# A change to a kernel

A Trainium2 kernel in Tile. Each change is traced through the code before it is run; then its result is given, and at the end why.

## The inputs

From the reference program:

~~~python
D_MODEL = 1024
BATCH = 1
SEQ = 256
DEPTH = 2
N_EVEN = (DEPTH + 1) // 2
N_ODD = DEPTH // 2
A_QK_DIM = 64
A_V_DIM = 2 * A_QK_DIM
A_WIDTH = D_MODEL // 2
A_HEADS = A_WIDTH // A_V_DIM
ROPE_DIM = A_QK_DIM // 4
ROPE_THETA = 500000.0
Q_BLOCK = 128
B_WIDTH = D_MODEL // 2
B_HEADS = 8
B_HEAD_DIM = B_WIDTH // B_HEADS
CONV_WIDTH = 4
LRU_C = 8.0
IN_WIDTH = 3 * A_WIDTH + 2 * B_WIDTH
POOL_WINDOWS = (2, 4, 8, 16)
POOL_GROUPS = len(POOL_WINDOWS)
POOL_GROUP_DIM = D_MODEL // POOL_GROUPS
FFN_DIM = 2816
N_EXPERTS = 8
TOP_K = 2
EXPERT_DIM = 3584
NORM_EPS = 1e-6
SUBLN_EPS = 1e-5
kernel_name = "hybrid_diffattn_rglru_pool_moe"
~~~

The reference program's inputs, by name, type and shape:

~~~text
x: float32 [1, 256, 1024]
ln_mix_even: float32 [1, 1024]
w_in_even: float32 [1, 1024, 2560]
lam_q1: float32 [1, 64]
lam_k1: float32 [1, 64]
lam_q2: float32 [1, 64]
lam_k2: float32 [1, 64]
subln_g: float32 [1, 128]
conv_w: float32 [1, 4, 512]
conv_b: float32 [1, 512]
rg_wa: float32 [1, 8, 64, 64]
rg_ba: float32 [1, 8, 64]
rg_wx: float32 [1, 8, 64, 64]
rg_bx: float32 [1, 8, 64]
rg_lam: float32 [1, 512]
w_out_even: float32 [1, 1024, 1024]
ln_ffn_even: float32 [1, 1024]
ffn_wg: float32 [1, 1024, 2816]
ffn_wu: float32 [1, 1024, 2816]
ffn_wd: float32 [1, 2816, 1024]
ln_mix_odd: float32 [1, 1024]
pool_w: float32 [1, 4, 256, 256]
pool_scale: float32 [1, 1024]
ln_ffn_odd: float32 [1, 1024]
router_w: float32 [1, 1024, 8]
moe_wg: float32 [1, 8, 1024, 3584]
moe_wu: float32 [1, 8, 1024, 3584]
moe_wd: float32 [1, 8, 3584, 1024]
final_g: float32 [1024]
~~~

## The kernel

This version passes the check below. Parts that the changes do not touch are left out, as marked.

~~~python
import math
from contextlib import ExitStack
import numpy as np
import concourse.bass as bass
import concourse.tile as tile
from concourse import mybir
from concourse._compat import with_exitstack
F32 = mybir.dt.float32
F32R = mybir.dt.float32r
BF16 = mybir.dt.bfloat16
I32 = mybir.dt.int32
U32 = mybir.dt.uint32
AF = mybir.ActivationFunctionType
OP = mybir.AluOpType
AX = mybir.AxisListType
P = 128
S = 256
D = 1024
KD = D // P
NT = S // P
W = 2048
H = 4
FFN = 2816
FC = FFN // 256
E = 8
ED = 3584
EC = ED // 256
WINDOWS = (2, 4, 8, 16)
# ... lines 29 to 34 stand in the diff
LAM_INIT = 0.8 - 0.6 * math.exp(-0.3 * 0)
C_MASK, C_TRI, C_ONE, C_IOTA, C_ROPE, C_BAND = 0, 128, 256, 384, 512, 576
NB = 3 * 4 * P
C_END = C_BAND + NB
Q_LNE, Q_LNF, Q_LNO, Q_LNR, Q_SUB, Q_CW, Q_CB, Q_BA, Q_BX, Q_LAM = 0, 8, 16, 24, 32, 33, 49, 53, 57, 61
Q_ID = 65
Q_END = Q_ID + P
R_FG, R_PS, R_LQ = 0, D, 2 * D
R_END = 2 * D + 256
@with_exitstack
def hybrid_kernel(ctx, tc, x, cst, prm, row, gate, rtr, w_in, w_out, w_gu, w_dn, w_pool, m_gu, m_dn, out):
    nc = tc.nc
    act, dve, pool, pe, sp = nc.scalar, nc.vector, nc.gpsimd, nc.tensor, nc.sync
    ctx.enter_context(tc.manual_schedule())
    keep = ctx.enter_context(tc.tile_pool(name="keep", bufs=1))
    raws = ctx.enter_context(tc.tile_pool(name="raws", bufs=RA))
    halves = ctx.enter_context(tc.tile_pool(name="halves", bufs=HB))
    ps = ctx.enter_context(tc.tile_pool(name="ps", bufs=1, space=bass.MemoryType.PSUM))
    def bank(tag, name):
        return ps.tile([P, 512], F32, tag=tag, name=name, bufs={"acc": 4, "gu": 3, "tp": 1}[tag])
    h = keep.tile([P, NT, D], F32, name="h")
    cs = keep.tile([P, C_BAND], F32, name="cs")
    pr = keep.tile([P, Q_END], F32, name="pr")
    act.dma_start(pr, prm)
    sp.dma_start(h[:, :, 0:512], x.rearrange("(t p) d -> p t d", p=P)[:, :, 0:512])
    ident = pr[:, Q_ID:Q_ID + P]
    junk = keep.tile([P, D // 2], BF16, name="junk")
    warm = keep.tile([P, 2], F32, name="warm")
    pool.memset(warm, 0.0)
    dve.memset(junk, 0.0)
    act.activation(warm, warm, AF.Copy)
    def keep_warm(n, src):
        b = bank("gu", "warm")
        for _ in range(n):
            pe.matmul(b[:, 0:src.shape[-1]], src[:, 0:P], src, start=True, stop=True)
    keep_warm(WARM[2], junk)
    order = [("in", w_in[i]) for i in range(10)]
    order += [("out", w_out[i]) for i in range(4)]
    for c in range(FC + 1):
        if c < FC:
            order += [("gu", w_gu[2 * c]), ("gu", w_gu[2 * c + 1])]
        if c > 0:
            order += [("dn", w_dn[c - 1])]
    order += [("pool", w_pool[0])]
    for n in range(E * EC + 1):
        if n < E * EC:
            order += [("mgu", m_gu[2 * n]), ("mgu", m_gu[2 * n + 1])]
# ... lines 82 to 103 stand in the diff
                s_ = slice(a * W // cut, (a + 1) * W // cut)
# ... lines 105 to 120 stand in the diff
    def run_quarters(parts, splits, jobs, eng):
        for q, mms in enumerate(parts):
            for job in jobs.get(q, ()):
                job()
            for piece, a in splits.get(q, ()):
                split_half(piece, a, eng)
            for job in jobs.get(q + 0.5, ()):
                job()
            for dst, l, r, start, stop in mms:
                l, r = (v_() if callable(v_) else v_ for v_ in (l, r))
                pe.matmul(dst, l, r, start=start, stop=stop)
    def run_piece(products, jobs=None, when=(0, 2), eng=None):
        i = at["piece"]
        at["piece"] += 1
# ... lines 135 to 148 stand in the diff
        if scale is None:
            act.activation(dh, src, AF.Copy)
            dve.tensor_sub(dl, src, dh.bitcast(F32))
        else:
            act.activation(dh, src, AF.Copy, scale=scale)
            dve.scalar_tensor_tensor(dl, src, scale, dh.bitcast(F32), op0=OP.mult, op1=OP.subtract)
    nwt = keep.tile([P, 2, 8], F32, name="nwt")
    def rstd_steps(dst, v_):
        t_ = nwt[:, 1, 0:v_.shape[-1]]
        return [lambda: dve.tensor_scalar(dst.bitcast(I32), v_.bitcast(I32), -0.5, float(0x5F1FFFF9), op0=OP.mult, op1=OP.add),
                lambda: dve.scalar_tensor_tensor(t_, dst, -0.703952253, dst, op0=OP.mult, op1=OP.mult),
                lambda: dve.tensor_mul(t_, t_, v_),
                lambda: dve.scalar_tensor_tensor(dst, t_, 0.703952253 * 2.38924456, dst, op0=OP.add, op1=OP.mult),
# ... lines 162 to 165 left out
    ssq = keep.tile([P, NT, 2], F32, name="ssq")
    rs = keep.tile([P, NT], F32, name="rs")
    idb = keep.tile([P, P], BF16, name="idb")
    def squares(j, ts=range(NT), src=h):
        for t in ts:
            act.activation(junk, src[:, t, j * 512:(j + 1) * 512], AF.Square, scale=1.0 / 32, accum_out=ssq[:, t, j:j + 1])
    def rs_steps():
        v_ = nwt[:, 0, 0:NT]
        return [lambda: dve.scalar_tensor_tensor(v_, ssq[:, :, 0], 1e-6, ssq[:, :, 1], op0=OP.add, op1=OP.add)] + rstd_steps(rs, v_)
# ... lines 175 to 177 left out
    def new_xt(name):
        return [keep.tile([P, KD, S], F32R, tag="x" + p, name=name + p, bufs=2) for p in "hl"]
    def transpose_pair(kk):
        b = bank("gu", f"xt{kk}").rearrange("p (k s) -> p k s", k=2)
        for k2 in range(2):
            for t in range(NT):
                k = 2 * kk + k2
                pe.transpose(b[:, k2, t * P:(t + 1) * P], h[:, t, k * P:(k + 1) * P], ident)
        return b
    def halve_pair(kk, b, dst, gain, between=None):
        ks = [(2 * kk + k2, b[:, k2, :]) for k2 in range(2)]
        for k, src in ks:
            act.activation(dst[0][:, k, :], src, AF.Copy, scale=gain[:, k:k + 1])
        for k, src in ks:
            dve.scalar_tensor_tensor(dst[1][:, k, :], src, gain[:, k:k + 1], dst[0][:, k, :].bitcast(F32),
                                     op0=OP.mult, op1=OP.subtract)
            for step in (between or ())[:3]:
                step()
            if between:
                del between[:3]
    rsr = keep.tile([P, S], F32, name="rsr")
    def rs_row_a(p):
        rows_["dg"] = p.tile([P, NT, P], F32, tag="dg", name="dg", bufs=1)
        for t in range(NT):
            dve.tensor_scalar(rows_["dg"][:, t, :], ident, rs[:, t:t + 1], None, op0=OP.mult)
    def rs_row_b():
        b = bank("tp", "rsr")
        for t in range(NT):
            pe.matmul(b[:, t * P:(t + 1) * P], cs[:, C_ONE:C_ONE + P], rows_["dg"][:, t, :], start=True, stop=True)
        act.activation(rsr, b[:, 0:S], AF.Copy)
    load_to(2)
    rows_ = {}
    with tc.tile_pool(name="mix", bufs=1) as mx:
        load_to(3)
        lq = mx.tile([P, 256], F32, name="lq")
        sp.dma_start(lq, row[:, R_LQ:R_END].to_broadcast([P, 256]))
        load_to(4)
        sp.dma_start(cs, cst[:, 0:C_BAND])
        gw = mx.tile([P, 4, 2, P], F32, name="gw")
        sp.dma_start(gw, gate)
        load_to(RA)
# ... lines 219 to 221 left out
        bs = [transpose_pair(kk) for kk in range(2)]
        for kk in range(2):
            halve_pair(kk, bs[kk], xt, lne)
        split_half(0, 0)
        def rest_of_x():
            bs = [transpose_pair(kk) for kk in range(2, 4)]
            split_half(0, 1, dve)
            squares(0)
            for kk in range(2):
                halve_pair(kk + 2, bs[kk], xt, lne)
            split_half(1, 0)
            squares(1)
            split_half(1, 1)
# ... lines 235 to 237 left out
        xb = mx.tile([P, 4, S + 4], F32, name="xb")
# ... lines 239 to 250 left out
        def prepare_more():
            act.activation(z, z, AF.Exp, scale=-1.0)
# ... lines 253 to 268 left out
        def prepare_c():
            pool.tensor_tensor(lv[:, 4:5], lv[:, 3:4], lv[:, 2:3], op=OP.subtract)
            pool.tensor_scalar(nlam, lv[:, 4:5], -LAM_INIT, None, op0=OP.add)
            pool.tensor_scalar(gs8, pr[:, Q_SUB:Q_SUB + 1], 1.0 - LAM_INIT, None, op0=OP.mult)
            pool.tensor_copy(idb, ident)
# ... lines 274 to 278 left out
        def channels(b):
            return P, lambda w: [(b[:, c, :], w(KD * c + k)[u], xt[t_][:, k, :], k == 0 and i == 0, k == KD - 1 and i == 2)
                                 for c in range(2) for i, (u, t_) in enumerate(PARTS) for k in range(KD)]
        def first_channels(bs):
            return P, lambda w: [(bs[c][:, 0:S], w(2 * k + c)[u], xt[t_][:, k, :], k == 0 and i == 0, k == KD - 1 and i == 2)
                                 for k4 in range(2) for i, (u, t_) in enumerate(PARTS) for c in range(2)
                                 for k in range(4 * k4, 4 * k4 + 4)]
        def tokens(bs, a):
            return 512, lambda w: [(bs[t], xt[t_][:, 4 * a + k, t * P:(t + 1) * P], w(k)[u], 4 * a + k == 0 and i == 0,
                                    4 * a + k == KD - 1 and i == 2)
                                   for k in range(4) for i, (u, t_) in enumerate(PARTS) for t in range(NT)]
        def ch_bank(nm):
            return bank("acc", nm).rearrange("p (c s) -> p c s", c=2)
        cv = mx.tile([P, 4, S], F32, name="cv")
        qk = mx.tile([P, NT, 2, 512], F32, name="qk")
        v = mx.tile([P, NT, 512], F32, name="v")
        qkT = [mx.tile([P, H, S], F32, name=f"{n}T") for n in "qk"]
        def xb_out(ch, b):
            dve.tensor_tensor(xb[:, ch, 4:], b, rsr, op=OP.mult)
        def conv(ch):
            act.activation(cv[:, ch, :], xb[:, ch, 4:], AF.Identity, bias=pr[:, Q_CB + ch:Q_CB + ch + 1],
                           scale=pr[:, Q_CW + 12 + ch:Q_CW + 13 + ch])
            for j in range(3):
                i = Q_CW + j * 4 + ch
                dve.scalar_tensor_tensor(cv[:, ch, :], xb[:, ch, 1 + j:1 + j + S], pr[:, i:i + 1], cv[:, ch, :],
                                         op0=OP.mult, op1=OP.add)
        ri = mx.tile([P, 2, 4, S], F32, name="ri")
        gbank = {}
        def gates_a(g, cc):
            b = gbank[g, cc] = bank("gu", f"g{g}{cc}").rearrange("p (c s) -> p c s", c=2)
# ... lines 309 to 316 left out
        la = mx.tile([P, 4, S], F32, name="la")
        th = mx.tile([P, 4, S], F32, name="th")
        a2, rec = ri[:, 0], th
        fl = "p c s -> p (c s)"
        def lru_a():
            for ch in range(4):
                act.activation(la[:, ch, :], ri[:, 0, ch, :], AF.Exp, scale=nsp[:, ch:ch + 1])
                act.activation(th[:, ch, :], ri[:, 0, ch, :], AF.Tanh, scale=psp[:, ch:ch + 1])
# ... lines 325 to 334 left out
        def qk_out(bs, a, t):
            act.activation(qk[:, t, a, :], bs[t], AF.Copy, scale=rs[:, t:t + 1])
        def v_out(bs, t):
            act.activation(v[:, t, :], bs[t], AF.Copy, scale=rs[:, t:t + 1])
        def rope(t, a):
# ... lines 340 to 342 left out
            co = cs[:, r0:r0 + 16].rearrange("p (o c) -> p o c", o=1).to_broadcast([P, 8, 16])
            dve.tensor_tensor(r_[:, 0], q8, co, op=OP.mult)
            for half in range(2):
                sn = cs[:, r0 + 16 + 8 * half:r0 + 24 + 8 * half].rearrange("p (o c) -> p o c", o=1).to_broadcast([P, 8, 8])
# ... lines 347 to 349 left out
        def qkT_a(a, hp):
            b = qb[a, hp] = bank("gu", f"qkT{a}{hp}").rearrange("p (h s) -> p h s", h=2)
            for h2 in range(2):
                for t in range(NT):
                    hd = 2 * hp + h2
                    pe.transpose(b[:, h2, t * P:(t + 1) * P], qk[:, t, a, hd * P:(hd + 1) * P], ident)
# ... lines 356 to 362 left out
        def scores_a(g):
            t, h0, hs = GROUPS[g]
            nk = (t + 1) * P
            bb = sb[g] = [bank("gu" if g == 1 else "acc", f"sc{t}{h0}{m}") for m in range(2)]
# ... lines 367 to 372 left out
        def scores_b(g):
            t, h0, hs = GROUPS[g]
            for m in range(2):
                gs = slice(4 * m + h0, 4 * m + h0 + hs)
                dve.tensor_reduce(mxs[:, t, gs], sb[g][m].rearrange("p (h s) -> p h s", h=hs), axis=AX.X, op=OP.max)
            for m in range(2):
                gs = slice(4 * m + h0, 4 * m + h0 + hs)
                dve.tensor_scalar(nmx[:, t, gs], mxs[:, t, gs], -0.125, None, op0=OP.mult)
        def scores_c(g):
            t, h0, hs = GROUPS[g]
            nk = (t + 1) * P
            for i in range(hs):
                e = es[t, h0 + i] = mx.tile([P, 2, S], F32, name="ex", bufs=4)
                for m in range(2):
                    c = 4 * m + h0 + i
                    act.activation(e[:, m, 0:nk], sb[g][m][:, i * nk:(i + 1) * nk], AF.Exp, bias=nmx[:, t, c:c + 1],
                                   scale=0.125, accum_out=sums[:, t, c:c + 1])
# ... lines 390 to 450 left out
        F = lambda f, *a: (lambda: f(*a))
# ... lines 452 to 461 left out
        run_piece(tokens(bk, 0), {0: [F(qk_out, bq, 0, 0), F(rope, 0, 0), F(qk_out, bq, 0, 1), F(rope, 1, 0),
                                      F(gates_a, 0, 1)],
                                  1: [F(gates_b, 0, 1), F(gates_a, 1, 0)], 2: [F(gates_b, 1, 0), F(gates_a, 1, 1)],
                                  3: [F(gates_b, 1, 1), lru_a]})
        run_piece(tokens(bk, 1), {1: [F(qkT_a, 0, 0)], 2: [F(qkT_a, 0, 1), F(qkT_b, 0, 0)], 3: [F(qkT_b, 0, 1), lru_b]})
        g0, g1 = ch_bank("g0"), ch_bank("g1")
        run_piece(channels(g0), {0: [F(qk_out, bk, 1, 0), F(rope, 0, 1), F(qk_out, bk, 1, 1), F(rope, 1, 1)], 1: [lru_c],
                                 3: [lru_d, F(qkT_a, 1, 0)]})
        run_piece(channels(g1), {0: [F(qkT_a, 1, 1), F(qkT_b, 1, 0), F(qkT_b, 1, 1), F(gb_a, g0[:, 0, :], 0), F(gb_a, g0[:, 1, :], 1)],
                                 1: [F(gb_b, 0)],
                                 2: [F(scores_a, 0), F(gb_b, 1)], 3: [F(scores_b, 0)]})
        bv = [bank("acc", f"v{t}") for t in range(NT)]
        run_piece(tokens(bv, 0), {0: [F(gb_a, g1[:, 0, :], 2), F(gb_a, g1[:, 1, :], 3)], 0.5: [F(scores_a, 1), F(scores_c, 0)],
                                  1: [F(scores_b, 1)], 2.5: [F(scores_c, 1), F(scores_d, 0)], 3: [F(scores_a, 2)]})
        run_piece(tokens(bv, 1), {0: [F(weights_a, 0), F(scores_b, 2)],
                                  0.5: [F(scores_c, 2), F(scores_d, 1), F(weights_b, 0, dve.tensor_copy)],
                                  1: [F(gb_b, 2)], 2.5: [F(scores_d, 2), F(gb_b, 3)]})
        late_jobs[0] = {0: [F(weights_a, 1), F(v_out, bv, 0), F(v_out, bv, 1)], 1: [F(weights_b, 1, act.copy), F(weights_a, 2)],
                        2: [F(values_a, 0), F(weights_b, 2, act.copy)], 3: [F(values_b, 0), F(values_a, 1)]}
        late_jobs[1] = {0: [F(values_b, 1), values_c], 2: [F(values_d, 0), F(values_d, 1)],
                        3: [F(outT_a, 0), F(outT_a, 1), F(outT_b, 0), F(outT_b, 1)]}
        acc, het = {}, {}
        def out_products(pc):
            if pc == 0:
                for n in range(2):
                    for t in range(NT):
                        acc[t, n] = bank("acc", f"wo{t}{n}")
            k0 = (4, 6, 0, 2)[pc]
            return 512, lambda w: [(acc[t, n], mt[t_][:, k0 + k, t * P:(t + 1) * P], w(2 * n + k)[u],
                                    pc == 0 and k == 0 and i == 0, pc == 3 and k == 1 and i == 2)
                                   for n in range(2) for t in range(NT) for k in range(2) for i, (u, t_) in enumerate(PARTS)]
        for pc in range(2):
            run_piece(out_products(pc), late_jobs[pc])
    late = ctx.enter_context(tc.tile_pool(name="late", bufs=1))
    rawb = ctx.enter_context(tc.tile_pool(name="rawb", bufs=RB))
    work_ctx = ExitStack()
    work = work_ctx.enter_context(tc.tile_pool(name="work", bufs=2))
    xt = new_xt("xf")
    def add_half(n, t):
        hv = h[:, t, n * 512:(n + 1) * 512]
        dve.tensor_add(hv, hv, acc[t, n])
    def norm_pair(kk, gain, dst, between=()):
        halve_pair(kk, transpose_pair(kk), dst, gain, between)
    run_piece(out_products(2))
    lnf = pr[:, Q_LNF:Q_LNF + 8]
    run_piece(out_products(3), {2.5: [F(add_half, 0, 0)], 3: [F(add_half, 0, 1), F(norm_pair, 0, lnf, xt)]})
    norm_pair(1, lnf, xt)
    rt_ = late.tile([P, 7, NT, E], F32, name="rt_")
    lg, rank, cmb, pos, off, tmp8, sgn = (rt_[:, i] for i in range(7))
    gt = late.tile([P, 3, NT], F32, name="gt")
    cnt = late.tile([P, E], F32, name="cnt")
    most = late.tile([P, 1], I32, name="most")
    mskb = late.tile([P, NT, E], BF16, name="mskb")
    sc4 = late.tile([P, NT, E, 4], F32R, name="sc4")
    iota = cs[:, C_IOTA:C_IOTA + P]
    trib = late.tile([P, 2, P], BF16, name="trib")
    ahead = late.tile([P, NT, E, 2, E], BF16, name="ahead")
    lower = late.tile([P, NT, E, E], BF16, name="lower")
    rw = late.tile([P, KD, E], F32, name="rw")
    ba = late.tile([P, W], F32R, tag="band", name="ba").rearrange("p (b g s) -> p b g s", g=4, s=P)
    bah, bal = ba[:, 0:3], ba[:, 3]
    def load_late():
        sp.dma_start(rw, rtr)
        ps_ = late.tile([P, D], F32, tag="hl", name="ps_")
        sp.dma_start(ps_, row[:, R_PS:R_PS + D].to_broadcast([P, D]))
        rows_["ps"] = ps_.rearrange("p (a g c) -> p a g c", a=2, g=2)
        bn = late.tile([P, NB], F32, tag="hh", name="bn")
        sp.dma_start(bn, cst[:, C_BAND:C_END])
        rows_["band"] = bn.rearrange("p (b g s) -> p b g s", g=4, s=P)
    def bands():
        for i in range(3):
            pool.tensor_copy(bah[:, i], rows_["band"][:, i])
        pool.tensor_tensor(bal, rows_["band"][:, 0], bah[:, 0].bitcast(F32), op=OP.subtract)
# ... lines 535 to 537 left out
        i8 = iota[:, 0:E]
        for t in range(NT):
            dve.tensor_tensor(lower[:, t], i8.rearrange("p (a b) -> p a b", a=1).to_broadcast([P, E, E]),
                              i8.rearrange("p (a b) -> p a b", b=1).to_broadcast([P, E, E]), op=OP.is_lt)
    def scale_pool(a):
        v_ = raw[MOE0 - 1][:, a * W // 2:(a + 1) * W // 2].rearrange("p (g k c) -> p g k c", g=2, k=2)
        for k in range(2):
            pool.tensor_tensor(v_[:, :, k, :], v_[:, :, k, :], rows_["ps"][:, a], op=OP.mult)
    def gate_up(bs, first):
        if first:
            return P, lambda w: [(bs[g], w(2 * k + g)[u], xt[t_][:, k, :], k == 0 and i == 0, k == KD - 1 and i == 2)
                                 for k4 in range(2) for g in range(2) for i, (u, t_) in enumerate(PARTS)
                                 for k in range(4 * k4, 4 * k4 + 4)]
        return P, lambda w: [(bs[g], w(KD * g + k)[u], xt[t_][:, k, :], k == 0 and i == 0, k == KD - 1 and i == 2)
                             for g in range(2) for i, (u, t_) in enumerate(PARTS) for k in range(KD)]
    def down(c):
        ht = het.pop(c)
        if c == 0:
            for n in range(2):
                for t in range(NT):
                    acc[t, n] = bank("acc", f"dn{t}{n}")
        return 512, lambda w: [(acc[t, n], ht[t_][:, k, t * P:(t + 1) * P], w(2 * n + k)[u], c == 0 and k == 0 and i == 0,
                                c == FC - 1 and k == 1 and i == 2)
                               for n in range(2) for t in range(NT) for k in range(2) for i, (u, t_) in enumerate(PARTS)]
    def hidden(j, bs, eng=pool):
        c, k = divmod(j, 2)
        if k == 0:
            het[c] = [work.tile([P, 2, S], F32R, name=n, bufs=2) for n in ("heth", "hetl")]
        th_, tl_ = het[c]
        gu = work.tile([P, 2, S], F32, name="gu_", bufs=1)
        sg = work.tile([P, S], F32, name="sg", bufs=1)
        he = work.tile([P, S], F32, name="he", bufs=1)
        for g in range(2):
            dve.tensor_tensor(gu[:, g, :], bs[g], rsr, op=OP.mult)
        act.activation(sg, gu[:, 0, :], AF.Silu)
        eng.tensor_tensor(he, sg, gu[:, 1, :], op=OP.mult)
        act.activation(th_[:, k, :], he, AF.Copy)
        eng.tensor_tensor(tl_[:, k, :], he, th_[:, k, :].bitcast(F32), op=OP.subtract)
# ... lines 576 to 578 left out
    first = [[bank("acc", f"gu{j}{g}")[:, 0:S] for g in range(2)] for j in range(2)]
    run_two([gate_up(bs, True) for bs in first],
            {0: [load_late], 1: [F(norm_pair, 2, lnf, xt), F(norm_pair, 3, lnf, xt)], 1.5: [F(squares, 0)], 2.5: [F(squares, 1)],
             3.5: [finish_rs, F(rs_row_a, work)]})
    for j in range(2, 2 * FC):
        b = bank("gu", f"gu{j}")
        bs = [b[:, g * S:(g + 1) * S] for g in range(2)]
        if j == 2:
            jobs = {2: [rs_row_b], 3.5: [F(hidden, 0, first[0], dve)]}
        elif j == 3:
            jobs = {0.5: [F(hidden, 1, first[1], dve)], 2.5: [F(hidden, 2, prev)]}
        else:
            jobs = {0.5: [F(hidden, j - 1, prev)]}
        if j == 5:
            jobs[1] = [bands]
        if j == 2 * FC - 1:
            jobs[2] = [F(scale_pool, 0), F(scale_pool, 1)]
        run_piece(gate_up(bs, False), jobs)
        prev = bs
        if j == 2 * FC - 1:
            more_slots([Again(keep.tile([P, W], F32, tag="xl", name="spare", bufs=2))])
        if j % 2:
            run_piece(down(j // 2 - 1), {0: [F(hidden, j, bs, dve)]} if j == 2 * FC - 1 else None)
# ... lines 602 to 604 left out
    run_piece(down(FC - 1), {1.5: [F(add_half, 0, 0)], 2: [F(squares, 0, (0,))], 2.5: [F(add_half, 0, 1)],
                             3: [F(squares, 0, (1,)), F(add_half, 1, 0), F(squares, 1, (0,))]}, (0,), pool)
    tb = [transpose_pair(kk) for kk in range(2)]
    add_half(1, 1)
    tb.append(transpose_pair(2))
    halve_pair(0, tb[0], xp, lno)
    squares(1, (1,))
# ... lines 612 to 615 left out
    split_half(MOE0, 1, pool)
    work_ctx.close()
    work = ctx.enter_context(tc.tile_pool(name="experts", bufs=2))
    more_slots([work.tile([P, W], F32, tag="y", name="once1", bufs=1)])
    hh, hl = (late.tile([P, NT, D], F32R, tag=t_, name=t_) for t_ in ("hh", "hl"))
    pz, pd = {}, {}
    for n in range(2):
        for t in range(NT):
            pz[t, n] = bank("acc", f"pw{t}{n}")
    pool_products = 256, lambda w: [(pz[t, n][:, g2 * 256:(g2 + 1) * 256], xp[t_][:, 4 * n + 2 * g2 + k2, t * P:(t + 1) * P],
                                     w(4 * n + 2 * g2 + k2)[u], k2 == 0 and i == 0, k2 == 1 and i == 2)
                                    for n in range(2) for t in range(NT) for g2 in range(2) for k2 in range(2)
                                    for i, (u, t_) in enumerate(PARTS)]
    def mixed_out(t, n):
        ns = slice(n * 512, (n + 1) * 512)
        halve(hh[:, t, ns], hl[:, t, ns], pz[t, n], rs[:, t:t + 1])
    def band(t, n):
        b = pd[t, n] = bank("acc", f"pd{t}{n}")
        for g2 in range(2):
            g = 2 * n + g2
            gs = slice(g * 256, (g + 1) * 256)
# ... lines 637 to 641 left out
            for i, (l, r) in enumerate(terms):
                pe.matmul(b[:, g2 * 256:(g2 + 1) * 256], l, r, start=i == 0, stop=i == len(terms) - 1)
    def band_out(t, n):
        hv = h[:, t, n * 512:(n + 1) * 512]
        dve.tensor_add(hv, hv, pd[t, n])
    run_piece(pool_products, {1: [F(norm_pair, 3, lno, xp)], 1.5: [F(mixed_out, 0, 0)],
                              2.5: [F(mixed_out, 1, 0)], 3.5: [F(mixed_out, 0, 1)]}, eng=pool)
    hT = keep.tile([P, KD, S], F32, tag="xh", name="hT", bufs=2)
    mixed_out(1, 1)
    def logits(b):
        for t in range(NT):
            for k in range(KD):
                pe.matmul(b[:, t * E:(t + 1) * E], hT[:, k, t * P:(t + 1) * P], rw[:, k, :], start=k == 0, stop=k == KD - 1)
    ones = cs[:, C_ONE:C_ONE + P].bitcast(BF16)
# ... lines 656 to 664 stand in the diff
    act.copy(hT[:, 0:2, :], tb[0])
    for t in range(NT):
        band_out(t, 1)
    dve.tensor_copy(hT[:, 2:4, :], tb[1])
    tb = [transpose_pair(kk) for kk in range(2, 4)]
    act.copy(hT[:, 4:6, :], tb[0])
    dve.tensor_copy(hT[:, 6:8, :], tb[1])
# ... lines 672 to 678 stand in the diff
    other, own = (lg.rearrange("p t (a b) -> p t a b", **{n: 1}).to_broadcast([P, NT, E, E]) for n in "ab")
    dve.tensor_tensor(ahead[:, :, :, 0, :], other, own, op=OP.is_equal)
    dve.tensor_tensor(ahead[:, :, :, 1, :], other, own, op=OP.is_gt)
    dve.tensor_tensor(ahead[:, :, :, 0, :], ahead[:, :, :, 0, :], lower, op=OP.mult)
    dve.tensor_reduce(rank, ahead, axis=AX.XY, op=OP.add)
    dve.tensor_scalar(mskb, rank, 1.5, None, op0=OP.is_lt)
    pp_ = bank("acc", "pos")
    pe.matmul(pp_[:, 0:E], trib[:, 0, :], mskb[:, 0, :], start=True, stop=True)
    pe.matmul(pp_[:, E:2 * E], trib[:, 1, :], mskb[:, 0, :], start=True, stop=False)
    pe.matmul(pp_[:, E:2 * E], trib[:, 0, :], mskb[:, 1, :], start=False, stop=True)
    for t in range(NT):
        pe.matmul(pp_[:, 2 * E:3 * E], trib[:, 1, :], mskb[:, t, :], start=t == 0, stop=t == NT - 1)
    keep_warm(WARM[1], ones)
    dve.tensor_scalar(off, mskb, 512.0, -512.0, op0=OP.mult, op1=OP.add)
    squares(1)
    def slot_scalars_a():
        dve.tensor_copy(cnt, pp_[:, 2 * E:3 * E])
# ... lines 696 to 699 left out
        dve.tensor_mul(gt[:, 0], gt[:, 0], rs)
    def slot_scalars_b():
        act.activation(gt[:, 1], gt[:, 0], AF.Tanh, scale=0.5)
        one8 = cs[:, C_ONE:C_ONE + E]
        for t in range(NT):
            dve.tensor_scalar(sc4[:, t, :, 0], one8, rs[:, t:t + 1], None, op0=OP.mult)
        for t in range(NT):
            dve.scalar_tensor_tensor(sc4[:, t, :, 1], one8, rs[:, t:t + 1], sc4[:, t, :, 0].bitcast(F32), op0=OP.mult, op1=OP.subtract)
        for t in range(NT):
            dve.scalar_tensor_tensor(cmb[:, t, :], sgn[:, t, :], gt[:, 1, t:t + 1], mskb[:, t, :], op0=OP.mult, op1=OP.add)
        for t in range(NT):
            dve.tensor_scalar(tmp8[:, t, :], cmb[:, t, :], rs[:, t:t + 1], 0.5, op0=OP.mult, op1=OP.mult)
# ... lines 712 to 716 left out
    xe = [keep.tile([P, 2, KD, P], F32R, tag="x" + "hl"[i], name=f"xe{i}", bufs=2) for i in range(2)]
    lnr = pr[:, Q_LNR:Q_LNR + 8]
    selT, scl, sel = {}, {}, {}
    def gather_a(e):
        s_ = sel[e] = late.tile([P, NT, P], F32R, tag="sel", name="sel", bufs=2)
        for t in range(NT):
            dve.tensor_scalar(s_[:, t, :], iota, pos[:, t, e:e + 1], None, op0=OP.is_equal)
    gb_ = {}
    def gather_b(e, kk, s_=None):
        s_ = (sel[e] if s_ is None else s_).bitcast(F32)
        b = gb_[kk] = bank("acc", f"xe{kk}").rearrange("p (k s) -> p k s", s=P)
        for k2 in range(2):
            k = 2 * kk + k2
            for t in range(NT):
                pe.matmul(b[:, k2], h[:, t, k * P:(k + 1) * P], s_[:, t], start=t == 0, stop=t == NT - 1)
    def gather_c(e, kk):
        x_ = xe[e % 2]
        for k2 in range(2):
            k = 2 * kk + k2
            act.activation(x_[:, 0, k, :], gb_[kk][:, k2], AF.Copy, scale=lnr[:, k:k + 1])
            dve.scalar_tensor_tensor(x_[:, 1, k, :], gb_[kk][:, k2], lnr[:, k:k + 1], x_[:, 0, k, :].bitcast(F32),
                                     op0=OP.mult, op1=OP.subtract)
    yt = {}
    def slots_a(e, s_=None):
        b = bank("tp", f"st{e}")
        for t in range(NT):
            pe.transpose(b[:, t * P:(t + 1) * P], (sel[e] if s_ is None else s_)[:, t, :].bitcast(F32), ident)
        if not yt:
            yt[0] = work.tile([P, 4, 512], F32R, tag="y", name="yt", bufs=1)
        selT[e] = yt[0][:, 2, e % 2 * S:(e % 2 + 1) * S]
        act.copy(selT[e], b[:, 0:S])
    def slots_b(e, s_=None, s4=None):
        b = bank("tp", f"sl{e}")
        for t in range(NT):
            pe.matmul(b[:, 0:4], (sel[e] if s_ is None else s_)[:, t, :], sc4[:, t, e, :] if s4 is None else s4[:, t, :],
                      start=t == 0, stop=t == NT - 1)
        s2 = scl[e] = work.tile([P, 2, 3], F32, tag="scl", name="scl", bufs=2)
        dve.tensor_copy(s2[:, :, 0:2], b[:, 0:4].rearrange("p (a b) -> p a b", b=2))
        dve.tensor_tensor(s2[:, :, 2], s2[:, :, 0], s2[:, :, 1], op=OP.add)
    yparts, ycc = {}, {}
    def scatter_a(e, n, y, pool_=None):
        yparts[e, n] = [yt[0][:, i] for i in range(2)] if pool_ is None else \
# ... lines 759 to 774 stand in the diff
                               for k in range(4) for i, (u, t_) in enumerate(PARTS)]
    def down_products(bs, ht, first, last):
        return 512, lambda w: [(bs[j], ht[t_][:, k, :], w(2 * j + k)[u], first and k == 0 and i == 0, last and k == 1 and i == 2)
                               for j in range(2) for k in range(2) for i, (u, t_) in enumerate(PARTS)]
    def expert_down(n):
        e, c = divmod(n, EC)
        if c == 0:
            ycc[e] = [bank("acc", f"y{e}{i}") for i in range(2)]
        return down_products(ycc[e], het.pop(n), c == 0, c == EC - 1)
    def expert_hidden_a(n, e, b):
        sg = work.tile([P, 256], F32, name="sg", bufs=1)
        he = het[n] = sg
        s2 = scl[e][:, :, 2]
        act.activation(sg, b[:, 0:256], AF.Silu, scale=s2[:, 0:1])
        dve.scalar_tensor_tensor(he, sg, s2[:, 1:2], b[:, 256:512], op0=OP.mult, op1=OP.mult)
    def expert_hidden_b(n):
        b = bank("tp", f"mt{n}").rearrange("p (k s) -> p k s", k=4)
        for k2 in range(2):
            pe.transpose(b[:, k2, :], het[n][:, k2 * P:(k2 + 1) * P], ident)
        het[n] = b
    def expert_hidden_c(n):
        b = het[n]
        het[n] = [work.tile([P, 2, P], F32R, name=t_, bufs=2) for t_ in ("heth", "hetl")]
        halve(*het[n], b[:, 0:2, :])
    split_half(MOE0 + 2, 0, pool)
    dve.tensor_add(pos, off, pp_[:, 0:2 * E].rearrange("p (t e) -> p t e", t=NT))
    gather_a(0)
    for kk in range(2):
# ... lines 803 to 808 stand in the diff
        jobs = [{}, {}, {}]
        def do(piece, q, f, *a):
            jobs[piece].setdefault(q, []).append(F(f, *a))
        if n == 0:
            for kk in range(2, 4):
                do(0, 0, gather_b, 0, kk)
                do(0, 0, gather_c, 0, kk)
            do(0, 1, finish_rs)
# ... lines 817 to 884 stand in the diff
        n = W // 2 // width
        parts = []
        for a in range(2):
            s_ = slice(a * W // 2, (a + 1) * W // 2)
            hi, lo = (halves.tile([P, W // 2], F32R, tag=tag, name="over" + tag) for tag in ("hi", "lo"))
            act.activation(hi, r[:, s_], AF.Copy)
            dve.tensor_tensor(lo, r[:, s_], hi.bitcast(F32), op=OP.subtract)
            parts.append((hi, lo))
        return lambda b: [x_[:, b % n * width:(b % n + 1) * width] for x_ in parts[b // n]]
    def run(products, src):
        width, mms = products
        for dst, l, r, start, stop in mms(whole(src, width)):
            pe.matmul(dst, l, r, start=start, stop=stop)
    def rest_of(e):
        s_ = late.tile([P, NT, P], F32R, tag="sel", name="sel", bufs=2)
        s4 = work.tile([P, NT, 4], F32R, name="s4", bufs=1)
        y = rawb.tile([P, W], F32, tag="raw", name="y")[:, 0:D].rearrange("p (j c) -> p j c", j=2)
        dve.memset(y, 0.0)
        for t in range(NT):
            dve.tensor_scalar(s_[:, t, :], iota, pos[:, t, bass.ds(e, 1)], -128.0, op0=OP.subtract, op1=OP.is_equal)
            dve.tensor_copy(s4[:, t, :], sc4[:, t, bass.ds(e, 1), :].bitcast(F32))
        for kk in range(KD // 2):
            gather_b(0, kk, s_)
            gather_c(0, kk)
        slots_a(0, s_)
        slots_b(0, s_, s4)
        with tc.For_i(0, EC, 1) as c:
            b = bank("gu", "go")
            for a in range(2):
                run(expert_gate_up(b, xe[0], a), m_gu[(e * EC + c) * 2 + a])
            expert_hidden_a(0, 0, b)
            expert_hidden_b(0)
            expert_hidden_c(0)
            bs = [bank("acc", f"yo{j}") for j in range(2)]
            run(down_products(bs, het.pop(0), True, True), m_dn[e * EC + c])
            for j in range(2):
# ... lines 921 to 928 stand in the diff
            rest_of(e_)
        norm_out()
def constants():
    c = np.zeros((P, C_END), np.float32)
    i = np.arange(P)
    c[:, C_MASK:C_MASK + P] = np.where(i[None, :] <= i[:, None], 0.0, NEG)
    c[:, C_TRI:C_TRI + P] = i[:, None] < i[None, :]
    c[:, C_ONE:C_ONE + P] = 1.0
    c[:, C_IOTA:C_IOTA + P] = i[None, :]
    inv = np.float32(500000.0) ** (-np.arange(0, 16, 2, dtype=np.float32) / np.float32(16))
    for t in range(NT):
        ang = ((i + t * P).astype(np.float32)[:, None] * inv[None, :]).astype(np.float32)
        co, si = np.cos(ang), np.sin(ang)
        c[:, C_ROPE + 32 * t:C_ROPE + 32 * t + 32] = np.concatenate([co, co, -si, si], 1)
    src, dst = np.arange(S)[:, None], np.arange(S)[None, :]
    bands = [[], [], []]
    for w in WINDOWS:
        inside = (src <= dst) & (src > dst - w)
        a = inside / np.minimum(dst + 1, w) - (src == dst)
        for i, (r, q) in enumerate(((0, 0), (0, P), (P, P))):
            bands[i].append(a[r:r + P, q:q + P])
# ... lines 950 to 956 left out
def wide_rows(w):
    return w.reshape(-1, 2, P, 2, 512).transpose(0, 2, 3, 1, 4).reshape(-1, P, W)
def channel_pairs(w):
    return w.reshape(KD, P, -1, 2, P).transpose(2, 1, 3, 0, 4).reshape(-1, P, W)
def by_row(w):
    return w.reshape(-1, P, 2, KD, P).transpose(0, 1, 3, 2, 4).reshape(-1, P, W)
def layout(i):
# ... lines 964 to 968 left out
    row = np.concatenate([g["final_g"].ravel(), g["pool_scale"].ravel(),
                          g["lam_q1"].ravel(), g["lam_q2"].ravel(), g["lam_k1"].ravel(), g["lam_k2"].ravel()])[None]
    gate = np.zeros((P, 4, 2, P), np.float32)
    for n, w in enumerate((g["rg_wa"][0], g["rg_wx"][0])):
# ... lines 973 to 980 left out
    def pair(a, b):
        n = a.shape[-1] // 256
        both = np.stack([a.reshape(2, 4, P, n, 256), b.reshape(2, 4, P, n, 256)], 4)
        return both.transpose(3, 0, 2, 1, 4, 5).reshape(2 * n, P, W)
    both = np.stack([g[n][0].reshape(KD, P, 2 * FC, P) for n in ("ffn_wg", "ffn_wu")], 0)
    w_gu = both.transpose(3, 2, 0, 1, 4).reshape(2 * FC, P, W)
    w_gu = np.concatenate([by_row(w_gu[:2]), w_gu[2:]], 0)
    w_dn = wide_rows(g["ffn_wd"][0])
    w_pool = g["pool_w"][0].reshape(4, 2, P, 256).transpose(2, 0, 1, 3).reshape(1, P, W)
    m_gu = np.concatenate([pair(g["moe_wg"][0, e], g["moe_wu"][0, e]) for e in range(E)], 0)
    m_dn = wide_rows(g["moe_wd"][0].reshape(E * ED, D))
    rtr = g["router_w"][0].reshape(KD, P, E).transpose(1, 0, 2)
    r = {"x": g["x"][0], "cst": constants(), "prm": prm, "row": row, "gate": gate, "rtr": rtr, "w_in": w_in,
         "w_out": w_out, "w_gu": w_gu, "w_dn": w_dn, "w_pool": w_pool, "m_gu": m_gu, "m_dn": m_dn}
    return {k: np.ascontiguousarray(v) for k, v in r.items()}
def kernel(**inputs):
# ... lines 997 to 1000 left out
    for name, a in layout(inputs).items():
        arrays[f"in_{name}"] = a
        args.append(nc.dram_tensor(f"in_{name}", a.shape, mybir.dt.from_np(a.dtype), kind="ExternalInput").ap())
    o = nc.dram_tensor("out_0", (S, D), F32, kind="ExternalOutput").ap()
# ... lines 1005 to 1007 left out
    return np.asarray(r.results[0]["out_0"]).reshape(1, S, D)
~~~

## The check

Each version is built for the chip and then run in the instruction-level simulator with its race detector on. The run must end, and the outputs must be finite and agree with the reference within bounds. A version can fail by a data race, a semaphore race, a deadlock, NaN or inf, wrong values, a read of memory that it has not written, or a refusal by the build. The simulator fills memory that was never written with NaN and refuses most reads of bytes that still belong to an earlier tile. Tile gives a tile its slot at its first write; tiles of one tag take their slots in the order in which the code first writes them, while other ready work may be reordered; a deadlock over slots is found when the kernel is built.

## Change 1, to the kernel above

~~~diff
--- before.py
+++ after.py
@@ -29,6 +29,7 @@
 NEG = -1.0e30
 RA, RB, HB = 5, 5, 5
 WARM = (10, 8, 8)
+NEAR = 20
 MOE0 = 10 + 4 + 3 * FC + 1
 PARTS = ((0, 0), (0, 1), (1, 0))
 HALLEY = math.sqrt(3 / 8)
@@ -82,22 +83,22 @@
         if n > 0:
             order += [("mdn", m_dn[n - 1])]
     raw, split, at = {}, {}, {"load": 0, "piece": 0}
-    slots = [raws] * RA
+    slots = [(raws, None)] * RA
     class Again:
         def __init__(self, t):
             self.t = t
         def tile(self, *a, **k):
             return self.t
     def more_slots(new):
-        slots[:0] = new
+        slots[:0] = [(s_, None) for s_ in new]
     def load_to(n):
         while at["load"] < min(n, len(order)):
             i = at["load"]
-            r = slots.pop(0)
+            r = slots.pop(0)[0]
             if hasattr(r, "tile"):
-                slots.append(r)
+                slots.append((r, i))
                 r = r.tile([P, W], F32, tag="raw", name=f"raw{i}")
-            cut = 2 if i < 2 or i == len(order) - 1 else 1
+            cut = 2 if i < 2 else 4 if i == len(order) - 1 else 1
             for a in range(cut):
                 if i == 0 and a:
                     sp.dma_start(h[:, :, 512:1024], x.rearrange("(t p) d -> p t d", p=P)[:, :, 512:1024])
@@ -105,16 +106,25 @@
                 sp.dma_start(r[:, s_], order[i][1][:, s_])
             raw[i] = r
             at["load"] += 1
+    def load_free():
+        while slots[0][1] is None or (slots[0][1], 1) in split:
+            load_to(at["load"] + 1)
+            if at["load"] == len(order):
+                break
     def on_pool(i, a):
-        return a and (i < 17 or MOE0 + 2 <= i < MOE0 + 12 or i > MOE0 and i % 3 == 1)
+        return a and i < len(order) - 12 and (i < 17 or MOE0 + 2 <= i < MOE0 + 12 or i > MOE0 and i % 3 == 1)
     def split_half(i, a, eng=None):
         if i >= len(order) or (i, a) in split:
             return
         s_ = slice(a * W // 2, (a + 1) * W // 2)
         r = raw[i][:, s_]
         hi, lo = split[i, a] = [halves.tile([P, W // 2], F32R, tag=tag, name=f"{tag}{i}{a}") for tag in ("hi", "lo")]
-        act.activation(hi, r, AF.Copy)
-        (eng or (pool if on_pool(i, a) else dve)).tensor_tensor(lo, r, hi.bitcast(F32), op=OP.subtract)
+        n = W // 2 if i < len(order) - 4 else W // 4
+        eng = eng or (pool if on_pool(i, a) else dve)
+        for q in range(0, W // 2, n):
+            act.activation(hi[:, q:q + n], r[:, q:q + n], AF.Copy)
+            (pool if n < W // 2 and (a, q) == (1, 0) else eng).tensor_tensor(lo[:, q:q + n], r[:, q:q + n], hi[:, q:q + n].bitcast(F32),
+                                                                   op=OP.subtract)
     def blocks(i, width):
         n = W // 2 // width
         return lambda b: [lambda u=u: split[i, b // n][u][:, b % n * width:(b % n + 1) * width] for u in range(2)]
@@ -135,14 +145,15 @@
         width, mms = products
         mms = mms(blocks(i, width))
         n = len(mms) // 4
-        load_to(i + 1 + len(slots))
-        run_quarters([mms[q * n:(q + 1) * n] for q in range(4)], {q: [(i + 2, a)] for a, q in enumerate(when)}, jobs or {}, eng)
+        load_free()
+        after = 2 if i < len(order) - NEAR else 1
+        run_quarters([mms[q * n:(q + 1) * n] for q in range(4)], {q: [(i + after, a)] for a, q in enumerate(when)}, jobs or {}, eng)
     def run_two(products, jobs):
         i = at["piece"]
         at["piece"] += 2
         m = [mms(blocks(i + j, width)) for j, (width, mms) in enumerate(products)]
         n = len(m[0]) // 2
-        load_to(i + 1 + len(slots))
+        load_free()
         run_quarters([m[j][a * n:(a + 1) * n] for a in range(2) for j in range(2)],
                      {2 * j + a: [(i + 2 + j, a)] for j in range(2) for a in range(2)}, jobs, None)
     def halve(dh, dl, src, scale=None):
@@ -656,9 +667,10 @@
     for n in range(2):
         for t in range(NT):
             band(t, n)
+    load_free()
     more_slots([Again(late.tile([P, W], F32, tag=t_, name="spare" + t_)) for t_ in ("band", "hl")]
                + [late.tile([P, W], F32, tag="hh", name="once2")])
-    load_to(MOE0 + 2 + len(slots))
+    load_free()
     for t in range(NT):
         band_out(t, 0)
     tb = [transpose_pair(kk) for kk in range(2)]
@@ -672,7 +684,7 @@
     lgb = bank("tp", "lg")
     logits(lgb)
     more_slots([Again(keep.tile([P, W], F32, tag="xh", name="spare3", bufs=2))])
-    load_to(MOE0 + 2 + len(slots))
+    load_free()
     keep_warm(WARM[0], ones)
     squares(0)
     dve.tensor_copy(lg, lgb[:, 0:NT * E].rearrange("p (t e) -> p t e", t=NT))
@@ -759,16 +771,18 @@
             [pool_.tile([P, W // 2], F32R, tag=t_, name="y" + t_)[:, 0:512] for t_ in ("hi", "lo")]
         halve(*yparts[e, n], y)
     ho = {}
-    def scatter_b(e, n, t):
-        b = bank("acc", f"sc{t}{n}")
+    def scatter_b(e, n, ts=range(NT)):
+        bs = {t: bank("acc", f"sc{t}{n}") for t in ts}
         for i in range(2):
-            pe.matmul(b, selT[e][:, t * P:(t + 1) * P], yparts[e, n][i], start=i == 0, stop=i == 1)
+            for t in ts:
+                pe.matmul(bs[t], selT[e][:, t * P:(t + 1) * P], yparts[e, n][i], start=i == 0, stop=i == 1)
         src = ho.get(0, h)
         if 1 not in ho:
             ho[1] = late.tile([P, NT, D], F32, tag="hh", name="ho")
         ns = slice(n * 512, (n + 1) * 512)
-        dve.tensor_add(ho[1][:, t, ns], src[:, t, ns], b)
-        if (e, n, t) == (0, 1, 1):
+        for t in ts:
+            dve.tensor_add(ho[1][:, t, ns], src[:, t, ns], bs[t])
+        if (e, n) == (0, 1) and NT - 1 in ts:
             ho[0] = ho[1]
     def expert_gate_up(b, x_, a):
         return 512, lambda w: [(b, x_[:, t_, 4 * a + k], w(k)[u], 4 * a + k == 0 and i == 0, 4 * a + k == KD - 1 and i == 2)
@@ -803,6 +817,9 @@
         gather_b(0, kk)
         gather_c(0, kk)
     N = E * EC
+    def final_gain(j):
+        rows_[j] = bank("gu", f"fg{j}")
+        pe.matmul(rows_[j], ident[0:2, j:j + 1].to_broadcast([2, P]), yt[0][0:2, 3].bitcast(F32), start=True, stop=True)
     last = len(order) - 1
     for n in range(N):
         e, c = divmod(n, EC)
@@ -817,68 +834,71 @@
             do(0, 2.5, slot_scalars_a)
             do(1, 0.5, slot_scalars_b)
         if n == 1:
-            do(0, 1, slots_b, 0)
-            do(0, 1.5, expert_hidden_a, 0, e, prev)
-            do(1, 1, expert_hidden_b, 0)
-            do(1, 2, expert_hidden_c, 0)
+            do(0, 3, slots_b, 0)
+            do(0, 3.5, expert_hidden_a, 0, e, prev)
+            do(1, 2, expert_hidden_b, 0)
+            do(1, 3, expert_hidden_c, 0)
         elif n:
             do(0, 1, expert_hidden_b, n - 1)
             do(0, 2, expert_hidden_c, n - 1)
         if n == 2:
             do(2, 1, counted)
+        if n == N - 2:
+            do(2, 2, final_gain, 0)
+        if n == N - 1:
+            do(0, 3, final_gain, 1)
         if c == 1 and e > 0:
             do(0, 1, scatter_a, e - 1, 0, ycc[e - 1][0])
-            do(1, 1, scatter_b, e - 1, 0, 0)
-            do(1, 3, scatter_b, e - 1, 0, 1)
+            do(1, 1, scatter_b, e - 1, 0, (0,))
+            do(1, 3, scatter_b, e - 1, 0, (1,))
             do(2, 1, scatter_a, e - 1, 1, ycc[e - 1][1])
         if c == 2 and e > 0:
-            do(0, 3, scatter_b, e - 1, 1, 0)
-            do(1, 1, scatter_b, e - 1, 1, 1)
+            do(0, 3, scatter_b, e - 1, 1, (0,))
+            do(1, 1, scatter_b, e - 1, 1, (1,))
         if c == 10:
             do(2, 1, slots_a, e)
-        if e + 1 < E and 4 <= c < 11:
-            if c == 4:
+        if e + 1 < E and c >= 8:
+            if c == 8:
                 do(2, 2, gather_a, e + 1)
-            elif c < 9:
-                do(1, 2, gather_b, e + 1, c - 5)
-                do(2, 0, gather_c, e + 1, c - 5)
-            elif c == 9:
-                do(1, 1, slots_b, e + 1)
+            elif c < 13:
+                do(1, 2, gather_b, e + 1, c - 9)
+                do(2, 0, gather_c, e + 1, c - 9)
+            else:
+                do(1, 3, slots_b, e + 1)
         b = bank("gu", f"mg{n}")
         run_piece(expert_gate_up(b, xe[e % 2], 0), jobs[0])
-        run_piece(expert_gate_up(b, xe[e % 2], 1), jobs[1], (0, 2) if n < N - 1 else ())
+        run_piece(expert_gate_up(b, xe[e % 2], 1), jobs[1])
         jobs[2].setdefault(0, []).insert(0, F(expert_hidden_a, n, e, b))
+        if n == EC:
+            sp.dma_start(yt[0][0:2, 3].bitcast(F32), row[:, R_FG:R_FG + D].rearrange("o (j c) -> (o j) c", j=2))
         if n == N - 1:
+            jobs[2][0].insert(0, F(split_half, last, 0))
             do(2, 2, expert_hidden_b, n)
             do(2, 3, expert_hidden_c, n)
-            do(2, 3, split_half, last, 0)
-            do(2, 3, split_half, last, 1)
         if n:
             run_piece(expert_down(n - 1), jobs[2])
         prev = b
     e = E - 1
-    def norm_out(scattered=lambda j, t: None):
-        hg = raws.tile([P, W], F32, tag="raw", name="ho").rearrange("p (t d) -> p t d", t=NT)
+    def norm_out(start=lambda: None):
+        o = raws.tile([P, W], F32, tag="raw", name="out").rearrange("p (t d) -> p t d", t=NT)
+        js = [slice(j * 512, (j + 1) * 512) for j in range(2)]
+        start()
         for j in range(2):
-            js = slice(j * 512, (j + 1) * 512)
-            for t in range(NT):
-                scattered(j, t)
-                squares(j, (t,), ho[0])
-                pool.tensor_tensor(hg[:, t, js], ho[0][:, t, js], rows_["fg"][:, js], op=OP.mult)
+            squares(j, src=ho[0])
+        for t in range(NT):
+            pool.tensor_tensor(o[:, t, js[0]], ho[0][:, t, js[0]], rows_[0], op=OP.mult)
         finish_rs()
+        for t in range(NT):
+            act.activation(o[:, t, js[0]], o[:, t, js[0]], AF.Copy, scale=rs[:, t:t + 1])
+            dve.scalar_tensor_tensor(o[:, t, js[1]], ho[0][:, t, js[1]], rs[:, t:t + 1], rows_[1], op0=OP.mult, op1=OP.mult)
+            for j in range(2):
+                sp.dma_start(out[t * P:(t + 1) * P, js[j]], o[:, t, js[j]])
+    def scatter_last():
+        scatter_a(e, 1, ycc[e][1], halves)
         for j in range(2):
-            js = slice(j * 512, (j + 1) * 512)
-            for t in range(NT):
-                if t:
-                    act.activation(hg[:, t, js], hg[:, t, js], AF.Copy, scale=rs[:, t:t + 1])
-                else:
-                    dve.tensor_scalar(hg[:, t, js], hg[:, t, js], rs[:, t:t + 1], None, op0=OP.mult)
-                sp.dma_start(out[t * P:(t + 1) * P, js], hg[:, t, js])
-    rows_["fg"] = raws.tile([P, W], F32, tag="raw", name="fg")[:, 0:D]
-    sp.dma_start(rows_["fg"], row[:, R_FG:R_FG + D].to_broadcast([P, D]))
+            scatter_b(e, j)
     run_piece(expert_down(N - 1), {2.5: [F(scatter_a, e, 0, ycc[e][0], halves)]})
-    scatter_a(e, 1, ycc[e][1], halves)
-    norm_out(lambda j, t: scatter_b(e, j, t))
+    norm_out(scatter_last)
     def whole(src, width):
         r = raws.tile([P, W], F32, tag="raw", name="over")
         sp.dma_start(r, src)
@@ -921,8 +941,7 @@
                 dve.tensor_add(y[:, j], y[:, j], bs[j])
         for j in range(2):
             scatter_a(0, j, y[:, j])
-            for t in range(NT):
-                scatter_b(0, j, t)
+            scatter_b(0, j)
     many = nc.values_load(most[0:1, 0:1], min_val=0, max_val=S)
     with tc.If(many > P):
         with tc.For_i(0, E, 1) as e_:
~~~

### Trace

1. The hunks in order.
 - Constants: `NEAR = 20`.
 - Slots: entries become `(r, i)` pairs, the last piece loads in 4 cuts, and `load_free` is new (tag `raw`).
 - `on_pool` and `split_half`: the last four pieces split in 512-column quarters, one on `pool` (tags `hi`, `lo`).
 - `run_piece` and `run_two`: call `load_free`, and `after` is 2 or 1.
 - Two `load_to` sites before the router become `load_free`, with one extra call before the spares.
 - `scatter_b`: takes `ts`, with banks of tag `acc`.
 - `final_gain(j)`: new, takes banks of tag `gu` and reads `yt[0][0:2, 3]`.
 - Expert loop: moves `slots_b`, `gather_*` and `expert_hidden_*`, adds a DMA into `yt[0][0:2, 3]`, and moves the last split.
 - `norm_out` and `scatter_last`: rewritten; the SBUF tile `fg` and its DMA are gone.
 - `rest_of`: calls `scatter_b(0, j)`.

2. Loads. `while slots[0][1] is None or (slots[0][1], 1) in split` loads into a slot only if its last occupant has both halves issued. Could a split find `raw[i + after]` absent? After `load_to(RA)`, loads 0 to 4 exist and the slots hold (raws,0)..(raws,4). The head of the kernel splits 0 and 1, so a `load_free` after that loads 5 and 6. At a middle piece i, occupants up to i+1 are split, so loads reach i+6 with five slots. `raw[i+2]` is there. At the end, `if at["load"] == len(order): break` stops the loop, so it does not spin. An `Again` entry carries its index in the same way, and the one-shot tiles enter with `None` and are taken at once. No starvation is seen.

3. `after`. Let L = len(order). Piece L-21 splits L-19. Piece L-20 uses `after` 1 and asks for L-19 again, which returns at `(i, a) in split`. Piece L-19 splits L-18, and so on, so no index is skipped. At n = N-1 the third piece is L-2: the inserted `F(split_half, last, 0)` issues (last,0) at quarter 0, the regular split is then a no-op for it, and (last,1) comes at quarter 2. Piece L-1 reads both through `split[i, b // n]`. The closing order is consistent.

4. Quartered split. For the last four pieces n = 512 and q = 0, 512. The `pool` part is a=1, q=0: `raw`, `hi` and `lo` all lie in SBUF, which GpSimd may use. All 1024 columns are covered by the two trips. Closed.

5. Expert loop moves. At c = 8 `gather_a(e+1)` writes `sel`; at c = 9..12 `gather_b` and `gather_c` take kk = 0..3; at c = 13 `slots_b(e+1)` writes `scl[e+1]` in piece 1. The first use is `expert_hidden_a` at c = 0 of the next expert, later. `sel[e]` is still read by `slots_a(e)` at c = 10 while `sel[e+1]` is written: tag `sel` has bufs=2. For expert 0, `slots_b(0)` at n = 1 quarter 3 precedes `expert_hidden_a` at 3.5. Closed.

6. `scatter_b(0, j)` with both t takes two `acc` banks. The last expert holds `ycc[7]` in two of four. `scatter_a(e, 0, ...)` at quarter 2.5 drains bank 0, since `down_products` runs j=0 in the first half; `scatter_a(e, 1, ...)` drains bank 1. Two free banks serve j=0, and the other two serve j=1. No slot cycle.

7. The source of the gain row. Section 3 of `yt[0]`: `yparts` uses sections 0 and 1 and `selT` section 2, so section 3 is otherwise unused. Does `yt[0]` exist at n == EC = 14? `slots_a(0)` runs at n = 10, so it does. The DMA fills [2, 512] from 1024 floats. `final_gain(0)` at n = N-2 = 110 reads it afterwards. The stationary `ident[0:2, j:j+1]` broadcast to [2, 128] is 1 in row j and 0 in the other, so all 128 output partitions get gain[j*512 + c]. Shapes are K=2, M=128, N=512: one bank of 2 KiB. The values would be right.

8. The `gu` banks. The order is mg109, mg110, fg0, mg111, fg1 over three slots. mg109 is read out by `expert_hidden_a(109)` before mg111 needs a slot, and mg110 by `expert_hidden_a(110)` before fg1. After that fg0 and fg1 stay held, and mg111's slot is left for "go" in `rest_of`. No deadlock is seen.

9. Who reads fg0 and fg1? In `final_gain`, `rows_[j] = bank("gu", f"fg{j}")`, and `bank` returns `ps.tile(...)` from the pool with `space=bass.MemoryType.PSUM`. No line copies it to SBUF; `rows_[j]` stays the PSUM tile. In `norm_out`:
 `pool.tensor_tensor(o[:, t, js[0]], ho[0][:, t, js[0]], rows_[0], op=OP.mult)`
 with `pool` bound at the top to `nc.gpsimd`. The question is whether `pool` could mean another engine there. `norm_out` has no parameter or local of that name; `scatter_a`'s argument is spelled `pool_`. So a GpSimd instruction takes a PSUM input. The removed code read `rows_["fg"]`, a tile of `raws` in SBUF, which was legal. The Trainium skill's PSUM page states that GpSimd cannot touch PSUM at all, and that any GpSimd op with a PSUM operand fails the back end's verifier ("GPSIMD Instructions cannot access PSUM"). This instruction is issued explicitly on GpSimd, so no engine choice can rescue it.

10. The remaining new operands. `dve.scalar_tensor_tensor(..., ho[0], rs, rows_[1], ...)` has one PSUM tensor input and an SBUF pointer scalar: legal, since the same page allows VectorE one PSUM tensor input. `act.activation(o, o, ...)` is in SBUF. `o` covers both j halves before its `dma_start`. `squares(j, src=ho[0])` runs after `start()`, so `ho` is complete, and `finish_rs` follows both. The second `norm_out()` inside the If repeats the same illegal instruction.

11. Weighing. Loads, splits, bank rotation and the gain arithmetic hold in the printed lines. The GpSimd multiply with `rows_[0]` in PSUM is present in every build, needs no particular schedule, and is caught before any run. The forecast is that the build refuses the kernel because of that operand.

Verdict before the run: the build refuses it (chance of passing: 3 in 100).

### Result

The version was refused by the build.

~~~text
ValueError: I-12503 (InstTensorTensor): ins[1], tensor 'fg0_12356', is in PSUM, which the Pool engine (nc.gpsimd) cannot read or write, and the compiler refuses it. Issue this instruction on nc.vector or nc.scalar, or give it a tensor in SBUF
  line 1025, in kernel: hybrid_kernel(tc, *args, o)
  line 901, in hybrid_kernel: norm_out(scatter_last)
  line 889, in norm_out: pool.tensor_tensor(o[:, t, js[0]], ho[0][:, t, js[0]], rows_[0], op=OP.mult)
~~~

## Trying a fix

Step 9 found this fault: `ins[1]`, tensor `fg0_12356` in PSUM, is `rows_[0]` at line 889, refused on `nc.gpsimd`. A repair has to supply an engine that reads PSUM, or give the instruction a tensor in SBUF. Moving the multiply to `dve` keeps the gain in its bank and mends both `norm_out` calls.

~~~diff
--- before.py
+++ after.py
@@ -887,5 +887,5 @@
             squares(j, src=ho[0])
         for t in range(NT):
-            pool.tensor_tensor(o[:, t, js[0]], ho[0][:, t, js[0]], rows_[0], op=OP.mult)
+            dve.tensor_tensor(o[:, t, js[0]], ho[0][:, t, js[0]], rows_[0], op=OP.mult)
         finish_rs()
         for t in range(NT):
~~~

VectorE may take one tensor input from PSUM, and `ho[0]` and `o` are in SBUF, so line 889 becomes legal. No tile, bank or slot is added. The data dependencies on `o` stay the same. The remaining risk is a second fault that the early refusal hid, such as a slot cycle among the `raw` loads, or trouble from `fg0` and `fg1` held across the conditional block. Neither shows in the printed lines, so a pass is likely. Chance of passing: 84 in 100.

The patched version was refused by the build.

~~~text
DOES NOT COMPILE: [INTERNAL_ERROR] [NCC_INLA001] Unhandled exception with message: === BIR verification failed ===
Reason: Instruction output is consumed by FP32r matmult I-4665 but is not rounded to FP32r
Instruction: I-4599
Opcode: DMACopy
Instruction Source: (DMACopy: I-4599)Source Kernel "kernel:"File "kernel.py",line 873
Output index: 0
Argument AP:
Access Pattern: [[2048,2],[1,512]]
Offset: 1536
Memory Location: {yt_4279}@SB<0,214912>(128x8192)#Internal DebugInfo: <yt_4279||[128, 4, 512]>
[cut]
~~~

### A second try, on top of the first

The first fault is gone; another that it hid now shows in a message cut after its first frames. The DMA at line 873 writes offset 1536 = 3 * 512 of `yt`, section 3, through `bitcast(F32)`, so nothing rounds it. `final_gain` reads it as F32, but `scatter_b` reads sections 0 to 2 of the same F32R tile. I-4665 is likely such a matmul, the verifier judging the memory location whole. Change 1's DMA into `yt[0][0:2, 3]` set it off. A repair can round the gain row to FP32r where it is written, or supply storage that no FP32r matmul reads. `rsr` is F32 with S = 256 columns, last read in `hidden`, and needs no new space. Four rows of 256 hold the 1024 gains, and two matmuls fill each bank.

~~~diff
--- before.py
+++ after.py
@@ -820,5 +820,7 @@
     def final_gain(j):
         rows_[j] = bank("gu", f"fg{j}")
-        pe.matmul(rows_[j], ident[0:2, j:j + 1].to_broadcast([2, P]), yt[0][0:2, 3].bitcast(F32), start=True, stop=True)
+        for i in range(2):
+            k = 2 * j + i
+            pe.matmul(rows_[j][:, i * S:(i + 1) * S], ident[0:4, k:k + 1].to_broadcast([4, P]), rsr[0:4, :], start=True, stop=True)
     last = len(order) - 1
     for n in range(N):
@@ -871,5 +873,5 @@
         jobs[2].setdefault(0, []).insert(0, F(expert_hidden_a, n, e, b))
         if n == EC:
-            sp.dma_start(yt[0][0:2, 3].bitcast(F32), row[:, R_FG:R_FG + D].rearrange("o (j c) -> (o j) c", j=2))
+            sp.dma_start(rsr[0:4, :], row[:, R_FG:R_FG + D].rearrange("o (j c) -> (o j) c", j=4))
         if n == N - 1:
             jobs[2][0].insert(0, F(split_half, last, 0))
~~~

No unrounded DMA then lands in `yt`, and `rsr` feeds only plain F32 matmuls. The identity column 2j + i picks the matching gain row. The second `start=True` in a bank clears bits, not data, so both halves stand. No space is added. The new risk is an unseen late use of `rsr` in left-out lines; the broadcast stationary operand could also still be refused. Both seem less likely than a pass. Chance of passing: 82 in 100.

The patched version passed the check.

The run confirms that the two patches together clear both refusals and that the patched version passes; it was not run on a chip. This cures the faults. The Pool multiply moves to VectorE, and the gains take four rows of `rsr`. "last read in `hidden`" holds for printed lines and guesses at the left-out ones. A separate F32 tile for the gain row would also do, if space allows. The first patch was built alone and was refused for the second fault; the second was not tried without the first.

## Why change 1 failed

GpSimd must not take a PSUM operand; the first message and the Trainium skill's PSUM page both say so, and VectorE may take one such tensor input.

The second rule comes from the second message: what a DMA from a kernel input, as here, writes for an FP32r matmul to consume must be rounded to FP32r where it is written. By the printed lines only a plain F32 matmul reads the gain's section of `yt`, so the verifier likely judges the whole memory location.

Before the change both rules were kept: `rows_["fg"]` was an F32 tile of `raws` in SBUF, filled by its own DMA and read only by the Pool multiply.

On a chip. The build refuses this version, so no program exists and nothing reaches a chip.

The trace in hindsight. The forecast was right, and step 9 decided it. Step 7 missed the second fault: it cleared section 3 of `yt[0]` as "otherwise unused" and did not ask what the F32R tile's other sections feed.

Three slips stand in step 1: "Two `load_to` sites before the router become `load_free`". The second of them, after `spare3`, follows `logits(lgb)`, so only the first stands before the router's products. Step 1 also calls `scatter_last` rewritten, but the diff adds it as a new function. Its line on `run_piece` and `run_two` gives `after` to both, but only `run_piece` has it. Step 6 names `scatter_b(0, j)`, the call in `rest_of`, where the last expert's call in `scatter_last` is `scatter_b(e, j)`. Step 2's "The head of the kernel splits 0 and 1" rests partly on left-out lines: `rest_of_x` is printed, but its call is not.

The first refusal left the load, split and bank orders of steps 2, 3, 6 and 8 unsettled. The patched version keeps those lines and passed, so no deadlock or race was found in them under the check.

To carry over. When a change moves an operand from an SBUF tile to a PSUM bank, check the engine of every instruction that reads or writes it: a GpSimd instruction must do neither, while VectorE may take one PSUM tensor input. When it puts a DMA into spare columns of an F32R tile, check what the rest of that tile feeds: the build may refuse unrounded data beside an FP32r matmul's operand.
